# A change to a kernel

A Trainium2 kernel in raw Bass. Each change is traced through the code before it is run; then its result is given, and at the end why.

## The inputs

From the reference program:

~~~python
D_MODEL = 1024
BATCH = 1
SEQ = 256
DEPTH = 2
N_MIXERS = 2
N_CONV_LAYERS = (DEPTH + 1) // 2
N_SSD_LAYERS = DEPTH // 2
RMS_EPS = 1e-6
FFN_RESIDUAL_WEIGHT = 0.5
D_FF = 2816
SC_WIDTH = 3
SSD_EXPAND = 2
D_INNER = SSD_EXPAND * D_MODEL
SSD_HEAD_DIM = 64
SSD_HEADS = D_INNER // SSD_HEAD_DIM
SSD_GROUPS = 8
SSD_HPG = SSD_HEADS // SSD_GROUPS
D_STATE = 128
SSD_CONV_WIDTH = 4
SSD_CONV_DIM = D_INNER + 2 * SSD_GROUPS * D_STATE
SSD_IN_DIM = D_INNER + SSD_CONV_DIM + SSD_HEADS
SSD_CHUNK = 128
N_MEM = 256
XA_HEADS = 4
XA_HEAD_DIM = D_MODEL // XA_HEADS
kernel_name = "hybrid_shortconv_ssd_macaron_memxattn"
~~~

The reference program's inputs, by name, type and shape:

~~~text
x: float32 [1, 256, 1024]
mem: float32 [1, 256, 1024]
ffn_norm: float32 [2, 2, 1024]
ffn_w_gate_up: float32 [2, 2, 1024, 5632]
ffn_w_down: float32 [2, 2, 2816, 1024]
mix_norm: float32 [2, 1024]
conv_w_in: float32 [1, 1024, 3072]
conv_kernel: float32 [1, 3, 1024]
conv_w_out: float32 [1, 1024, 1024]
ssd_w_in: float32 [1, 1024, 6176]
ssd_conv_kernel: float32 [1, 4, 4096]
ssd_conv_bias: float32 [1, 4096]
ssd_dt_bias: float32 [1, 32]
ssd_a_log: float32 [1, 32]
ssd_d_skip: float32 [1, 32]
ssd_gate_norm: float32 [1, 2048]
ssd_w_out: float32 [1, 2048, 1024]
xa_norm: float32 [2, 1024]
xa_mem_norm: float32 [2, 1024]
xa_w_q: float32 [2, 1024, 1024]
xa_w_kv: float32 [2, 1024, 2048]
xa_w_o: float32 [2, 1024, 1024]
final_norm: float32 [1024]
~~~

## The kernel

This version passes the check below. Parts that the changes do not touch are left out, as marked.

~~~python
from contextlib import ExitStack
import numpy as np
import concourse.bass as bass
from concourse import mybir
F32 = mybir.dt.float32
F32R = mybir.dt.float32r
ALU = mybir.AluOpType
ACT = mybir.ActivationFunctionType
AX = mybir.AxisListType
P = 128
SEQ = 256
D_MODEL = 1024
# ... lines 13 to 18 left out
GROUPS = 8
HPG = 4
HD = 64
SSD_HEADS = GROUPS * HPG
CHUNK = 128
# ... lines 24 to 28 left out
UNIT_W = KT * P
DOWN_W = FT // 2 * P
SLOTS = 4
# ... lines 32 to 40 left out
C_DSKIP = C_ALOG + SSD_HEADS
C_EYE = C_DSKIP + SSD_HEADS
C_TRI = C_EYE + P
C_MASK = C_TRI + P
C_ALL = C_MASK + P
NORM_MIX0, NORM_XA0, NORM_MIX1, NORM_XA1, NORM_FINAL, NORM_MEM = 1, 2, 5, 6, 8, 9
PHASES = [
    ("gu0", 44, UNIT_W), ("down0", 16, DOWN_W), ("conv_in", 24, UNIT_W), ("conv_out", 8, UNIT_W),
    ("q0", 8, UNIT_W), ("k0", 8, UNIT_W), ("v0", 8, UNIT_W), ("o0", 8, UNIT_W),
    ("gu1", 44, UNIT_W), ("down1", 16, DOWN_W), ("gu2", 44, UNIT_W), ("down2", 16, DOWN_W),
    ("z", 16, UNIT_W), ("xbc", 32, UNIT_W), ("ssd_out", 16, UNIT_W),
    ("q1", 8, UNIT_W), ("k1", 8, UNIT_W), ("v1", 8, UNIT_W), ("o1", 8, UNIT_W),
    ("gu3", 44, UNIT_W), ("down3", 16, DOWN_W),
]
LAST_NORM = 8
def plan():
    first, uses, n, used = {}, {}, 0, [0] * 4
    for name, units, _ in PHASES:
        first[name], uses[name] = n, list(used)
# ... lines 60 to 64 left out
    return first, uses, n
def trunk(nc, x_t, mem_t, small, w_gu, w_down, w_conv_in, w_conv_out, w_z, w_xbc, w_dt, w_ssd_out,
          w_q, w_k, w_v, w_o, out_t):
    first, uses, n_units = plan()
# ... lines 69 to 71 left out
    with ExitStack() as ctx:
# ... lines 73 to 77 left out
        def f32_at(name, cols, offset):
            return nc.alloc_sbuf_tensor_at(name, [P, cols], F32, offset=offset)[:, :]
        def sem(name):
            return ctx.enter_context(nc.semaphore(name))
        x = sb("x", [P, KT, SEQ])
        h_hi, h_lo = sb("h_hi", [P, KT, SEQ], F32R), sb("h_lo", [P, KT, SEQ], F32R)
        (a_hi, a_hi_at), (a_lo, a_lo_at) = (sb_at(n, [P, FT, SEQ], F32R) for n in ("a_hi", "a_lo"))
        raw = sb("raw", [P, SLOTS, DOWN_W])
        w_hi, w_hi_at = zip(*(sb_at(f"w_hi{s}", [P, DOWN_W], F32R) for s in range(SLOTS)))
        w_lo, w_lo_at = zip(*(sb_at(f"w_lo{s}", [P, DOWN_W], F32R) for s in range(SLOTS)))
# ... lines 88 to 93 left out
        decay = nc.alloc_sbuf_tensor_at("decay", [P, GROUPS, 2, HPG * CHUNK], F32, offset=mark + (-mark) % 32)
# ... lines 95 to 103 left out
        m = over("m", [P, 2 * HPG * CHUNK])
        wdt = over("wdt", [P, KT, SSD_HEADS])
        assert at[0] <= nc.sbuf_base
        cst = sb("cst", [P, C_ALL])
        ones = sb("ones", [P, P])
        eye_r, mask_r = (sb(n, [P, P], F32R) for n in ("eye_r", "mask_r"))
        ssq, sq = sb("ssq", [P, SEQ]), sb("sq", [P, SEQ])
        root, var, rms, rms_k, rms_mem = sb("root", [P, SEQ]), sb("var", [P, SEQ]), sb("rms", [P, SEQ]), sb("rms_k", [P, SEQ]), sb("rms_mem", [P, SEQ])
        t1_all, t2_all, gate_all = (sb(n, [P, 2, SEQ]) for n in ("t1", "t2", "gate"))
        t1, t2, gate = ([t[:, i] for i in range(2)] for t in (t1_all, t2_all, gate_all))
        padded = sb("padded", [P, 4 + SEQ])
        acc = [sb(f"acc{i}", [P, SEQ]) for i in range(2)]
        pt_hi, pt_lo = a_hi[:, 16:18, :], a_lo[:, 16:18, :]
        tile = 4 * SEQ
        m = [m[:, :], f32_at("m1", 2 * HPG * CHUNK, a_hi_at + 16 * tile)]
        c_t = [f32_at(f"c_t{i}", SEQ, at_) for i, at_ in enumerate((a_hi_at + 20 * tile, a_hi_at + 21 * tile, a_lo_at + 20 * tile))]
        mx, neg_mx, tot, inv_tot = (sb(n, [P, 2]) for n in ("mx", "neg_mx", "tot", "inv_tot"))
        act_xbc = [raw[:, s, UNIT_W:UNIT_W + SEQ] for s in range(4)]
        b_nat = [f32_at(f"b_nat{i}", P, at_ + 4 * UNIT_W) for i, at_ in enumerate((w_hi_at[0], w_lo_at[0]))]
        state = f32_at("state", GW, w_hi_at[2] + 4 * UNIT_W)
        xn = sb("xn", [P, 2, GW])
        xd = sb("xd", [P, 2, GW])
        normed = [t[:, i] for t in (t1_all, t2_all, gate_all, xd) for i in range(2)]
        first_squares = [t[:, i] for t in (t1_all, t2_all) for i in range(2)]
        y_off, xs = t1
        y = [t2_all, sb("y1", [P, 2, GW])]
        sq_y, zs = sq, gate_all
        var_y, rms_y = sb("var_y", [P, 2]), sb("rms_y", [P, 2])
        rms_n, var_n, root_n, sum_y, root_y = (sb(n, [P, 2]) for n in ("rms_n", "var_n", "root_n", "sum_y", "root_y"))
        H = SSD_HEADS
        d = {n: sb("dt_" + n, [P, 2, H]) for n in ("sp", "nacum")}
        for i, n in enumerate(("x", "abs", "e", "u", "ln", "c", "inv", "da")):
            c0 = UNIT_W + SEQ + i % 2 * 2 * H
            d[n] = raw[:, i // 2, c0:c0 + 2 * H].rearrange("p (c h) -> p c h", c=2)
        a_exp, e_acum, dsd, rest = (sb(n, [P, H]) for n in ("a_exp", "e_acum", "dsd", "rest"))
        tri = cst[:, C_TRI:C_TRI + P]
        bank = [ctx.enter_context(nc.psum_tensor(f"bank{i}", [P, 512], F32)) for i in range(8)]
        mem_in, gain_in, cst_in, dt_in = sem("mem_in"), sem("gain_in"), sem("cst_in"), sem("dt_in")
        x_in = [sem(f"x_in{c}") for c in range(KT // 2)]
        square_ready = sem("square_ready")
        landed = [sem(f"landed{s}") for s in range(SLOTS)]
        hi_ready, lo_ready = sem("hi_ready"), sem("lo_ready")
        unit_done = sem("unit_done")
        evac = [sem(f"evac{b}") for b in range(4)]
        silu_ready = sem("silu_ready")
        ahi_ready, a_ready = sem("ahi_ready"), sem("a_ready")
        x_ready = sem("x_ready")
        hhi_ready, h_ready = sem("hhi_ready"), sem("h_ready")
        ssq_step, ss_done = sem("ssq_step"), sem("ss_done")
        consts = sem("consts")
# ... lines 154 to 160 stand in the diff
        pt_done, pthi_ready, pt_ready = sem("pt_done"), sem("pthi_ready"), sem("pt_ready")
        o_done, ohi_ready, o_ready = sem("o_done"), sem("ohi_ready"), sem("o_ready")
        dt_done, dt_x, dt_e, dt_u, dt_ln, dt_a = (sem(n) for n in ("dt_done", "dt_x", "dt_e", "dt_u", "dt_ln", "dt_a"))
        da_ready = sem("da_ready")
        acum_done, acum_ready, acum_exp, dsd_ready = sem("acum_done"), sem("acum_ready"), sem("acum_exp"), sem("dsd_ready")
        l_done, decay_ready = sem("l_done"), sem("decay_ready")
        normed_ready, conv_begun, xbc_ready, y_added = (sem(n) for n in ("normed_ready", "conv_begun", "xbc_ready", "y_added"))
        cb_done, bn_ready, m_ready = sem("cb_done"), sem("bn_ready"), sem("m_ready")
        xt_done, xn_ready, xd_ready, xs_ready = sem("xt_done"), sem("xn_ready"), sem("xd_ready"), sem("xs_ready")
        state_done, st_ready = sem("state_done"), sem("st_ready")
        yoff_ready, ysum_ready, rmsy_ready = sem("yoff_ready"), sem("ysum_ready"), sem("rmsy_ready")
        y_done, yo_done, zs_ready, y_ready, ysq_ready, yn_ready = (
            sem(n) for n in ("y_done", "yo_done", "zs_ready", "y_ready", "ysq_ready", "yn_ready"))
        yt_done, yhi_ready, yt_ready = sem("yt_done"), sem("yhi_ready"), sem("yt_ready")
        out_ready, out_landed = sem("out_ready"), sem("out_landed")
        def at_least(eng, s, value):
            if isinstance(value, int) and value <= 0:
                return
            eng.wait_ge(s, value)
        def gain(b, k):
            return cst[:, C_GAIN + b * KT + k:C_GAIN + b * KT + k + 1]
        def col(c0, i):
            return cst[:, c0 + i:c0 + i + 1]
        def bank_use(phase, t, banks=4):
            return t % banks, uses[phase][t % banks] + t // banks
        FFN_A = {0: 0, 1: FT + KT + KT, 2: 2 * FT + 2 * KT, 3: 3 * FT + 3 * KT}
        CONV_A, Q_A = FT, {0: FT + KT, 1: 3 * FT + 2 * KT}
        X_COUNT = {"down0": 0, "conv_out": KT, "down1": 2 * KT, "down2": 3 * KT, "down3": 4 * KT}
        OUT_NORM = {"down0": 1, "conv_out": 2, "o0": 3, "down1": 4, "down2": 5, "ssd_out": 6, "o1": 7, "down3": 8}
        SS_INDEX = {0: 0, "mem": 1, 1: 2, 2: 3, 3: 4, 4: 5, 5: 6, 6: 7, 7: 8, 8: 9}
        def ssq_count(b):
# ... lines 192 to 201 left out
        SSD_STEPS = 4 * (GROUPS + 3) + 2
        SSD_UNITS = 4 * GROUPS + KT
        block = ctx.enter_context(nc.Block())
        @block.sync
        def _(sp):
            sp.dma_start(cst[:, 0:C_CONVK], small[:, 0:C_CONVK]).then_inc(gain_in, 16)
            def load(n, src, i=0):
                at_least(sp, lo_ready, n - SLOTS + 1 + SLOTS * i)
                sp.dma_start(raw[:, n % SLOTS, 0:width[n]], src).then_inc(landed[n % SLOTS], 16)
            def load_x(c):
                sp.dma_start(x[:, 2 * c:2 * c + 2, :], x_t[:, 2 * c:2 * c + 2, :]).then_inc(x_in[c], 16)
            def load_phase(name, w, units):
                n0 = first[name]
# ... lines 215 to 221 left out
                if name == "gu0":
                    sp.dma_start(cst[:, C_CONVK:C_ALL], small[:, C_CONVK:C_ALL]).then_inc(cst_in, 16)
                    sp.dma_start(mem[:, :, :], mem_t).then_inc(mem_in, 16)
# ... lines 225 to 227 left out
                else:
                    with sp.Fori(1, units // SLOTS) as i:
# ... lines 230 to 232 left out
            whole = {"conv_in": w_conv_in, "conv_out": w_conv_out, "z": w_z, "xbc": w_xbc, "ssd_out": w_ssd_out}
            for name, units, _ in PHASES:
# ... lines 235 to 238 left out
                if name == "ssd_out":
                    sp.dma_start(mem[:, :, :], mem_t).then_inc(mem_in, 16)
                if name == "down1":
                    sp.dma_start(wdt[:, :, :], w_dt).then_inc(dt_in, 16)
            for k in range(KT):
                sp.wait_ge(out_ready, k + 1)
                sp.dma_start(out_t[:, k, :], a_out(k)).then_inc(out_landed, 16)
            sp.wait_ge(out_landed, 16 * KT)
        @block.scalar
        def _(act):
            def copy(out, in_, scale=1.0):
                return nc.scalar.activation(out, in_, ACT.Copy, scale=scale)
            def split(n, i=0):
# ... lines 252 to 255 left out
                at_least(act, unit_done, n - SLOTS + 1 + SLOTS * i)
                copy(w_hi[s][:, 0:width[n]], raw[:, s, 0:width[n]]).then_inc(hi_ready, 1)
# ... lines 258 to 260 left out
            def new_h(b, k):
                copy(h_hi[:, k, :], x[:, k, :], gain(b, k)).then_inc(hhi_ready, 1)
            def a_part(j, count, src, signal, i=None):
                act.wait_ge(*signal)
                copy(a_hi[:, j, :], src).then_inc(ahi_ready, 1)
            def ffn_unit(f, n, s, i, j_of, opening=False):
# ... lines 267 to 276 left out
                else:
                    copy(j_of(a_hi), t2[q][:, :]).then_inc(ahi_ready, 1)
# ... lines 279 to 299 left out
            def conv():
                n0 = first["conv_in"]
                for t in range(3 * KT):
# ... lines 303 to 305 left out
                    if t % 3 == 2:
                        b, use = bank_use("conv_in", t)
                        act.wait_ge(evac[b], use + 1)
                        copy(a_hi[:, t // 3, :], t2[t // 3 % 2][:, :]).then_inc(ahi_ready, 1)
                project_out("conv_out", 1)
            def attention(layer):
                n0 = first[f"q{layer}"]
                for s in range(24):
# ... lines 314 to 316 left out
                    for h in range(HEADS):
                        if s == 11 + 2 * h:
                            act.wait_ge(max_ready, HEADS * layer + h + 1)
                            for tt in range(2):
                                nc.scalar.activation(probs[h][:, tt, :], bank[5][:, tt * 256:tt * 256 + 256], ACT.Exp,
                                                     bias=neg_mx[:, tt:tt + 1], accum_out=tot[:, tt:tt + 1]).then_inc(exp_ready, 1)
                        if s == 19 + 2 * h:
                            o_part(layer, h)
                    if s < KT:
                        act.wait_ge(mem_val, KT * layer + s + 1)
                        copy(mn_hi[:, s, :], gate[s % 2][:, :]).then_inc(mem_hi, 1)
                        b, use = bank_use(f"q{layer}", s)
                        act.wait_ge(evac[b], use + 1)
                        copy(a_hi[:, KT + s, :], t2[s % 2][:, :]).then_inc(ahi_ready, 1)
                    elif s < 2 * KT:
                        act.wait_ge(unit_done, n0 + s + 1)
                        copy(k_hi[:, s - KT, :], bank[s % 4][:, 0:N_MEM]).then_inc(kv_hi, 1)
                    elif s % 2:
                        act.wait_ge(unit_done, n0 + s + 1)
                        c = (s - 2 * KT) // 2
                        for mt in range(2):
                            copy(v_hi[:, mt, c * 256:c * 256 + 256], bank[2 * (c % 2) + mt][:, 0:256]).then_inc(kv_hi, 1)
# ... lines 339 to 343 left out
            def pt_part(layer, h):
                act.wait_ge(pt_done, HEADS * layer + h + 1)
                at_least(act, o_done, HEADS * layer + h)
                copy(pt_hi[:, :, :], bank[6][:, 0:512].rearrange("p (a n) -> p a n", a=2)).then_inc(pthi_ready, 1)
            def o_part(layer, h):
                act.wait_ge(o_done, HEADS * layer + h + 1)
                copy(a_hi[:, 2 * h:2 * h + 2, :], bank[7][:, 0:512].rearrange("p (a n) -> p a n", a=2)).then_inc(ohi_ready, 1)
            def decays(l):
                g, c = l // 2, l % 2
                act.wait_ge(l_done, l + 1)
                for r in range(HPG):
                    hd = g * HPG + r
                    ins = nc.scalar.activation(decay[:, g, c, r * P:r * P + P], bank[5 + l % 2][:, r * P:r * P + P],
                                               ACT.Exp, bias=d["nacum"][:, c, hd:hd + 1])
                ins.then_inc(decay_ready, 1)
            def ssd():
                nz = first["z"]
                lcount = 0
                for s in range(16):
# ... lines 363 to 367 left out
                    if s == 1:
                        act.wait_ge(dt_x, 1)
                        nc.scalar.activation(d["e"][:, :, :], d["abs"][:, :, :], ACT.Exp, scale=-1.0).then_inc(dt_e, 1)
                        nc.scalar.activation(a_exp[:, :], cst[:, C_ALOG:C_ALOG + H], ACT.Exp).then_inc(dt_e, 1)
                        act.wait_ge(dt_u, 1)
                        nc.scalar.activation(d["ln"][:, :, :], d["u"][:, :, :], ACT.Ln).then_inc(dt_ln, 1)
                    if s % 2:
                        act.wait_ge(unit_done, nz + s + 1)
                        g = s // 2
                        for tt in range(2):
                            b = 2 * (g % 2) + tt
                            copy(z[:, tt, g * GW:g * GW + GW], bank[b][:, 0:GW], rms_n[:, tt:tt + 1]).then_inc(evac[b], 1)
                    if s == 2:
                        act.wait_ge(acum_ready, 2)
                        nc.scalar.activation(e_acum[:, :], d["nacum"][:, 1, :], ACT.Exp, scale=-1.0).then_inc(acum_exp, 1)
                        nc.scalar.activation(dsd[:, :], rest[:, :], ACT.Exp).then_inc(acum_exp, 1)
# ... lines 384 to 388 left out
                for k in range(KT):
                    act.wait_ge(normed_ready, k + 1)
                    copy(h_hi[:, k, :], normed[k]).then_inc(hhi_ready, 1)
                nx = first["xbc"]
                for t in range(SSD_STEPS):
                    G, q = divmod(t, 4)
                    if t < SSD_UNITS:
                        split(nx + t + AHEAD)
                    g = G - 4
                    if 0 <= g < GROUPS and q == 1:
                        act.wait_ge(yt_done, g + 1)
                        for u in range(2):
                            j = 2 * g + u
                            copy(a_hi[:, j, :], bank[5][:, u * SEQ:u * SEQ + SEQ], col(C_GATE, j)).then_inc(yhi_ready, 1)
                    if G < GROUPS:
                        act.wait_ge(unit_done, nx + t + 1)
                        at_least(act, xbc_ready, t - 1)
                        nc.scalar.activation(acc[t % 2][:, :], bank[q][:, 0:SEQ], ACT.Identity, bias=col(C_SSDB, t),
                                             scale=col(C_SSDK, 4 * t + 3)).then_inc(conv_begun, 1)
                    if 0 < t <= 4 * GROUPS:
                        silu_xbc(*divmod(t - 1, 4))
                    g = G - 2
                    if 0 <= g < GROUPS and q == 2:
                        act.wait_ge(state_done, g + 1)
                        at_least(act, yo_done, g)
                        copy(state, bank[4][:, 0:GW]).then_inc(st_ready, 1)
                    g = G - 1
                    if 0 <= g < GROUPS:
                        if q == 1:
                            act.wait_ge(cb_done, 2 * g + 2)
                            at_least(act, state_done, g - 1)
                            copy(b_nat[g % 2], bank[6][:, 256:384]).then_inc(bn_ready, 1)
                        if q == 2:
                            act.wait_ge(xt_done, g + 1)
                            at_least(act, y_done, g)
                            at_least(act, xs_ready, g)
                            copy(xn[:, :, :], bank[5][:, :].rearrange("p (a n) -> p a n", a=2)).then_inc(xn_ready, 1)
                            at_least(act, y_added, g)
                            for r in range(HPG):
                                ins = copy(xd[:, :, r * HD:r * HD + HD], bank[5][:, :].rearrange("p (a n) -> p a n", a=2)[:, :, r * HD:r * HD + HD],
                                           col(C_DSKIP, g * HPG + r))
                            ins.then_inc(xd_ready, 1)
                    g = G - 2
                    if 0 <= g < GROUPS:
                        if q == 1:
                            at_least(act, y_ready, g)
                            nc.scalar.activation(zs[:, :, :], z[:, :, g * GW:g * GW + GW], ACT.Silu).then_inc(zs_ready, 1)
                    g = G - 3
                    if 0 <= g < GROUPS and q == 1:
                        act.wait_ge(y_ready, g + 1)
                        for c in range(2):
                            if g or c:
# ... lines 441 to 447 left out
            def silu_xbc(G, q):
                b, use = bank_use("xbc", q)
                act.wait_ge(evac[b], use + G + 1)
                if q == 0:
                    at_least(act, cb_done, 2 * G)
                elif q == 1:
                    at_least(act, yo_done, G - 2)
                else:
                    at_least(act, xt_done, G)
                out = c_t[G % 3] if q == 1 else act_xbc[q]
# ... lines 458 to 471 left out
            copy(eye_r[:, :], cst[:, C_EYE:C_EYE + P]).then_inc(consts, 1)
            copy(mask_r[:, :], cst[:, C_MASK:C_MASK + P]).then_inc(consts, 1)
# ... lines 474 to 483 left out
        def _(dve):
            chain = [0]
            def step(ins):
                chain[0] += 1
                ins.then_inc(dve_step, 1)
                dve.wait_ge(dve_step, chain[0])
            def tt(out, a, b, op=ALU.mult):
                return nc.vector.tensor_tensor(out, a, b, op)
            def stt(out, a, scalar, b, op0=ALU.mult, op1=ALU.mult):
                return nc.vector.scalar_tensor_tensor(out=out, in0=a, scalar=scalar, in1=b, op0=op0, op1=op1)
            def rest_of(lo, value, hi):
                return tt(lo, value, hi.bitcast(F32), ALU.subtract)
# ... lines 496 to 501 left out
            def new_h(b, k):
                dve.wait_ge(hhi_ready, H_FIRST[b] + k + 1)
                stt(h_lo[:, k, :], x[:, k, :], gain(b, k), h_hi[:, k, :].bitcast(F32), op1=ALU.subtract).then_inc(h_ready, 1)
            def norm(b, out=None):
                dve.wait_ge(ss_done, SS_INDEX[b] + 1)
                out = (rms if out is None else out)[:, :]
                nc.vector.tensor_scalar(var[:, :], bank[4][:, 0:SEQ], 1.0 / D_MODEL, EPS, ALU.mult, ALU.add).then_inc(var_ready, 1)
                dve.wait_ge(root_ready, SS_INDEX[b] + 1)
                inverse_root(out, var[:, :], root[:, :])
            def inverse_root(out, v, root_v):
                step(nc.vector.reciprocal(out, root_v))
                step(tt(root_v, v, out))
                step(tt(root_v, root_v, out))
# ... lines 515 to 518 left out
            def ffn_unit(f, n, s, i, j, opening=False):
# ... lines 520 to 526 left out
                if not up:
                    at_least(dve, silu_ready, FT * f + j - 1)
                    tt(t1[q][:, :], bank[b][:, 0:SEQ], rms[:, :]).then_inc(evac[b], 1)
                else:
                    dve.wait_ge(silu_ready, FT * f + j + 1)
                    at_least(dve, a_ready, FFN_A[f] + j - 1)
                    tt(t2[q][:, :], bank[b][:, 0:SEQ], gate[q][:, :]).then_inc(evac[b], 1)
# ... lines 534 to 546 left out
            def project_out(phase, per_tile, banks, with_scale):
                n0 = first[phase]
                for k in range(KT):
# ... lines 550 to 553 left out
                    if with_scale:
                        tt(acc[k % 2][:, :], bank[b][:, 0:SEQ], rms_k[:, :]).then_inc(evac[b], 1)
                        dve.wait_ge(evac[b], use + 1)
                        tt(x[:, k, :], x[:, k, :], acc[k % 2][:, :], ALU.add).then_inc(x_ready, 1)
                    else:
                        tt(x[:, k, :], bank[b][:, 0:SEQ], x[:, k, :], ALU.add).then_inc(evac[b], 1)
# ... lines 560 to 565 left out
            def conv():
                n0 = first["conv_in"]
                for t in range(3 * KT):
# ... lines 569 to 575 left out
                    if q == 0:
                        tt(t1[0][:, :], bank[b][:, 0:SEQ], rms_k[:, :]).then_inc(evac[b], 1)
# ... lines 578 to 580 left out
                    elif q == 1:
                        tt(padded[:, 2:2 + SEQ], bank[b][:, 0:SEQ], t1[0][:, :]).then_inc(evac[b], 1)
                        split(n0 + t + AHEAD)
                        dve.wait_ge(evac[b], use + 1)
                        step(nc.vector.tensor_scalar(acc[0][:, :], padded[:, 0:SEQ], col(C_CONVK, 3 * j), None, ALU.mult))
                        for w in range(1, 3):
                            step(stt(acc[0][:, :], padded[:, w:w + SEQ], col(C_CONVK, 3 * j + w), acc[0][:, :], op1=ALU.add))
                    else:
                        at_least(dve, a_ready, CONV_A + j - 1)
                        tt(t2[j % 2][:, :], bank[b][:, 0:SEQ], acc[0][:, :]).then_inc(evac[b], 1)
# ... lines 591 to 593 left out
            def softmax_max(layer, h):
# ... lines 595 to 598 left out
                nc.vector.tensor_scalar(neg_mx[:, :], mx[:, :], -1.0, None, ALU.mult).then_inc(max_ready, 1)
            def softmax_norm(layer, h):
                dve.wait_ge(exp_ready, 2 * (HEADS * layer + h) + 2)
                step(nc.vector.reciprocal(inv_tot[:, :], tot[:, :]))
                for t in range(2):
                    nc.vector.tensor_scalar(probs[h][:, t, :], probs[h][:, t, :], inv_tot[:, t:t + 1], None,
                                            ALU.mult).then_inc(probs_ready, 1)
# ... lines 606 to 612 left out
            def attention(layer):
                n0 = first[f"q{layer}"]
                for s in range(24):
# ... lines 616 to 624 left out
                    if s < KT:
# ... lines 626 to 629 left out
                        stt(gate[s % 2][:, :], mem[:, s, :], gain(NORM_MEM + layer, s), rms_mem[:, :]).then_inc(mem_val, 1)
                        dve.wait_ge(unit_done, n0 + s + 1)
                        b, use = bank_use(f"q{layer}", s)
                        at_least(dve, a_ready, Q_A[layer] + s - 1)
                        tt(t2[s % 2][:, :], bank[b][:, 0:SEQ], rms_k[:, :]).then_inc(evac[b], 1)
# ... lines 635 to 650 left out
                            cols = slice(c * 256, c * 256 + 256)
                            rest_of(v_lo[:, mt, cols], bank[b][:, 0:256], v_hi[:, mt, cols]).then_inc(evac[b], 1)
                        if s > 16:
                            pt_part(layer, (s - 17) // 2)
                        split(n0 + s + AHEAD)
                    for h in range(HEADS):
                        if s == 11 + 2 * h:
                            softmax_norm(layer, h)
                o_part(layer, 3)
                project_out(f"o{layer}", 1, 4, False)
            def heads_over(t, g):
                return t[:, g * HPG:g * HPG + HPG].unsqueeze(2).broadcast_to((P, HPG, HD))
            def dt_chain():
                dve.wait_ge(dt_done, 1)
                for c in range(2):
                    step(stt(d["x"][:, c, :], bank[7][:, c * H:c * H + H], rms_n[:, c:c + 1],
                             cst[:, C_DTB:C_DTB + H], op1=ALU.add))
                stt(d["abs"][:, :, :], d["x"][:, :, :], -1.0, d["x"][:, :, :], op1=ALU.max).then_inc(dt_x, 1)
                dve.wait_ge(dt_e, 2)
                nc.vector.tensor_scalar(d["u"][:, :, :], d["e"][:, :, :], 1.0, None, ALU.add).then_inc(dt_u, 1)
                dve.wait_ge(dt_u, 1)
                step(stt(d["c"][:, :, :], d["u"][:, :, :], -1.0, d["e"][:, :, :], op0=ALU.add, op1=ALU.subtract))
                step(nc.vector.reciprocal(d["inv"][:, :, :], d["u"][:, :, :]))
                step(tt(d["c"][:, :, :], d["c"][:, :, :], d["inv"][:, :, :]))
                dve.wait_ge(dt_ln, 1)
                step(tt(d["c"][:, :, :], d["ln"][:, :, :], d["c"][:, :, :], ALU.subtract))
                step(stt(d["sp"][:, :, :], d["x"][:, :, :], 0.0, d["c"][:, :, :], op0=ALU.max, op1=ALU.add))
                for c in range(2):
                    ins = stt(d["da"][:, c, :], d["sp"][:, c, :], -1.0, a_exp[:, :])
                ins.then_inc(da_ready, 1)
            def acum_chain():
                dve.wait_ge(acum_done, 1)
                nc.vector.tensor_scalar(d["nacum"][:, :, :], bank[7][:, 64:64 + 2 * H].rearrange("p (c h) -> p c h", c=2),
                                        -1.0, None, ALU.mult).then_inc(acum_ready, 1)
                dve.wait_ge(acum_ready, 1)
                tt(rest[:, :], bank[7][:, 128:128 + H], d["nacum"][:, 0, :], ALU.add).then_inc(acum_ready, 1)
            def ssd():
                nz = first["z"]
                for s in range(16):
                    split(nz + s + AHEAD)
                    if s == 0:
                        norm(NORM_MIX1)
                        nc.vector.tensor_scalar(var_n[:, :], bank[4][:, 256:260].rearrange("p (a b) -> p a b", a=2)[:, :, 0],
                                                1.0 / D_MODEL, EPS, ALU.mult, ALU.add).then_inc(small_var_ready, 1)
# ... lines 695 to 700 left out
                    if s == 3:
                        dve.wait_ge(acum_exp, 2)
                        tt(dsd[:, :], dsd[:, :], d["sp"][:, 0, :]).then_inc(dsd_ready, 1)
                        dve.wait_ge(dsd_ready, 1)
                    if s >= 4 and s < 12:
                        k = s - 4
                        stt(normed[k], x[:, k, :], gain(NORM_MIX1, k), rms[:, :]).then_inc(normed_ready, 1)
# ... lines 708 to 711 left out
                nx = first["xbc"]
                for t in range(SSD_STEPS):
                    G, q = divmod(t, 4)
                    g = G - 4
                    if 0 <= g < GROUPS and q == 1:
                        dve.wait_ge(yhi_ready, 2 * g + 2)
                        for u in range(2):
# ... lines 719 to 726 stand in the diff
                        for w in range(3):
                            late = 3 - w
                            ins = stt(o[:, late:SEQ], bank[q][:, 0:SEQ - late], col(C_SSDK, 4 * t + w), o[:, late:SEQ], op1=ALU.add)
                            if w < 2:
# ... lines 731 to 742 stand in the diff
                    if 0 <= g < GROUPS and q == 2:
                        dve.wait_ge(xd_ready, g + 1)
                        at_least(dve, yt_done, g - 1)
                        dve.wait_ge(y_done, g + 1)
                        tt(y[g % 2][:, :, :], bank[7][:, :].rearrange("p (a n) -> p a n", a=2), xd[:, :, :], ALU.add).then_inc(y_added, 1)
                    g = G - 1
                    if 0 <= g < GROUPS:
                        if q == 1:
                            dve.wait_ge(bn_ready, g + 1)
                        if q in (1, 2):
                            c = q - 1
                            dve.wait_ge(decay_ready, 2 * g + 2)
                            at_least(dve, y_done, g - 1)
                            for r in range(HPG):
                                hd = g * HPG + r
                                ins = stt(m[g % 2][:, c * 512 + r * P:c * 512 + r * P + P], decay[:, g, c, r * P:r * P + P],
                                          d["sp"][:, c, hd:hd + 1], bank[6][:, c * P:c * P + P])
                            ins.then_inc(m_ready, 1)
                        if q == 2:
                            dve.wait_ge(xn_ready, g + 1)
# ... lines 763 to 774 stand in the diff
                    tt(x[:, k, :], bank[b][:, k // 4 * SEQ:k // 4 * SEQ + SEQ], x[:, k, :], ALU.add).then_inc(evac[b], 1)
                    split(nx + SSD_UNITS + k + AHEAD)
                    new_h(OUT_NORM["ssd_out"], k)
            nc.vector.memset(ones[:, :], 1.0).then_inc(ones_set, 1)
            step(nc.vector.memset(padded[:, 0:4], 0.0))
            dve.wait_ge(gain_in, 16)
            for k in range(KT):
                if k == 2:
# ... lines 783 to 799 left out
            for k in range(KT):
                stt(a_out(k), x[:, k, :], gain(NORM_FINAL, k), rms[:, :]).then_inc(out_ready, 1)
        @block.gpsimd
        def _(pool):
            steps = [0]
            chain = [0]
            def square_sum(src, k):
                if k == 0:
                    nc.gpsimd.tensor_tensor(ssq[:, :], src, src, ALU.mult).then_inc(ssq_step, 1)
                    steps[0] += 1
                    return
                nc.gpsimd.tensor_tensor(sq[:, :], src, src, ALU.mult).then_inc(ssq_step, 1)
# ... lines 812 to 841 left out
            def inverse_root_y():
                def step(ins, done=pool_step):
                    ins.then_inc(done, 1)
                    if done is pool_step:
                        chain[0] += 1
                        pool.wait_ge(pool_step, chain[0])
                r, v, w = rms_y[:, :], var_y[:, :], root_y[:, :]
                step(nc.gpsimd.tensor_scalar(v, sum_y[:, :], 1.0 / GW, EPS, ALU.mult, ALU.add))
                step(nc.gpsimd.tensor_scalar(r.bitcast(mybir.dt.int32), v.bitcast(mybir.dt.int32), -0.5, float(0x5f3759df), ALU.mult, ALU.add))
                for i in range(3):
                    step(nc.gpsimd.tensor_tensor(w, v, r, ALU.mult))
                    step(nc.gpsimd.tensor_tensor(w, w, r, ALU.mult))
                    step(nc.gpsimd.tensor_scalar(w, w, -0.5, 1.5, ALU.mult, ALU.add))
                    step(nc.gpsimd.tensor_tensor(r, w, r, ALU.mult), rmsy_ready if i == 2 else pool_step)
            def ssd():
                for t in range(SSD_STEPS):
                    G, q = divmod(t, 4)
                    g = G - 3
                    if 0 <= g < GROUPS and q == 2:
                        pool.wait_ge(ysq_ready, 2 * g + 2)
                        at_least(pool, yn_ready, 2 * g)
                        inverse_root_y()
                    g = G - 3
                    if 0 <= g < GROUPS and q == 0:
                        pool.wait_ge(yoff_ready, g + 1)
                        pool.wait_ge(y_added, g + 1)
                        nc.gpsimd.tensor_tensor(y[g % 2][:, 1, :], y[g % 2][:, 1, :], y_off, ALU.add).then_inc(ysum_ready, 1)
                        pool.wait_ge(ysum_ready, g + 1)
                        pool.wait_ge(zs_ready, g + 1)
                        nc.gpsimd.tensor_tensor(y[g % 2][:, :, :], y[g % 2][:, :, :], zs[:, :, :], ALU.mult).then_inc(y_ready, 1)
# ... lines 872 to 892 left out
        def _(pe):
            def mm(out, lhs, rhs, start, stop, check=False):
                return nc.tensor.matmul(out, lhs, rhs, start=start, stop=stop, skip_group_check=check)
            def three(out, lh, ll, rh, rl, start, stop, check=False):
                mm(out, lh, rh, start, False, check)
                mm(out, lh, rl, False, False, check)
                return mm(out, ll, rh, False, stop, check)
            def half(out, k):
                return out[:, k // 4 * SEQ:k // 4 * SEQ + SEQ]
            def unit(n, out, blocks, k0, r_hi, r_lo, start, stop, i=0, ready=None, check=False):
                s = n % SLOTS
                pe.wait_ge(lo_ready, n + 1 + SLOTS * i)
                for k in range(blocks):
# ... lines 906 to 908 left out
                    ins = three(out[:, 0:SEQ], w_hi[s][:, w], w_lo[s][:, w], r_hi[:, k0 + k, :], r_lo[:, k0 + k, :],
                                start and k == 0, stop and k == blocks - 1, check)
                ins.then_inc(unit_done, 1)
            def norm(b):
                pe.wait_ge(ssq_step, ssq_count(b))
                at_least(pe, var_ready, SS_INDEX[b])
                ins = mm(bank[4][:, 0:SEQ], ones[:, :], ssq[:, :], True, True)
                if b == NORM_MIX1:
                    for t in range(2):
                        ins = mm(bank[4][:, 256 + 2 * t:258 + 2 * t], ssq[:, t * P:t * P + P], ones[:, 0:2], True, True)
                ins.then_inc(ss_done, 1)
            def free(phase, t, banks=4, i=0):
                b, use = bank_use(phase, t, banks)
                at_least(pe, evac[b], use + i)
                return bank[b]
            def ffn(f):
                b = {0: 0, 1: 3, 2: 4, 3: 7}[f]
                n0, name = first[f"gu{f}"], f"gu{f}"
# ... lines 927 to 934 left out
                n0 = first[name]
# ... lines 936 to 1019 left out
            def output_tile(layer, t, k0, k1):
                n = first[f"o{layer}"] + t
# ... lines 1022 to 1024 left out
                for k in range(k0, k1):
# ... lines 1026 to 1028 left out
                    ins = three(bank[t % 4][:, 0:SEQ], w_hi[n % SLOTS][:, w], w_lo[n % SLOTS][:, w], a_hi[:, k, :], a_lo[:, k, :],
# ... lines 1030 to 1036 left out
            def decays(l):
                g, c = l // 2, l % 2
                at_least(pe, decay_ready, l - 1)
                out = bank[5 + l % 2]
                mm(out[:, :].rearrange("p (r n) -> p r n", r=HPG), eye_r[:, :], mask_r[:, :].unsqueeze(1).broadcast_to((P, HPG, CHUNK)), True, False, True)
                for r in range(HPG):
                    hd = g * HPG + r
                    ins = mm(out[:, r * P:r * P + P], d["da"][:, c, hd:hd + 1].broadcast_to((P, P)), tri, False, r == HPG - 1, True)
                ins.then_inc(l_done, 1)
            def ssd():
                nz = first["z"]
                lcount = 0
                for s in range(16):
# ... lines 1050 to 1056 left out
                    if s == 0:
                        norm(NORM_MIX1)
                        pe.wait_ge(dt_in, 16)
                        for t in range(2):
                            lt = slice(t * P, t * P + P)
                            for k in range(KT):
                                for part in (h_hi, h_lo):
                                    ins = mm(bank[7][:, t * H:t * H + H], part[:, k, lt].bitcast(F32), wdt[:, k, :],
                                             k == 0 and part is h_hi, k == KT - 1 and part is h_lo)
                        ins.then_inc(dt_done, 1)
                    if s == 2:
                        pe.wait_ge(da_ready, 1)
                        for cc in range(2):
                            mm(bank[7][:, 64 + cc * H:64 + cc * H + H], tri, d["da"][:, cc, :], True, True)
                        mm(bank[7][:, 128:128 + H], ones[:, :], d["da"][:, 0, :], True, True).then_inc(acum_done, 1)
# ... lines 1072 to 1075 left out
                nx = first["xbc"]
                for t in range(SSD_STEPS):
                    G, q = divmod(t, 4)
                    if G < GROUPS:
                        unit(nx + t, free("xbc", t), KT, 0, h_hi, h_lo, True, True, ready=(h_ready, H_EXTRA) if t == 0 else None)
                    elif t < SSD_UNITS:
                        k = t - 4 * GROUPS
# ... lines 1083 to 1085 left out
                    g = G - 1
                    if 0 <= g < GROUPS and q == 0:
                        pe.wait_ge(xbc_ready, 4 * g + 2)
                        at_least(pe, m_ready, 2 * g)
                        at_least(pe, bn_ready, g)
                        if g == 0:
                            pe.wait_ge(decay_ready, 16)
                        for c in range(2):
                            lc = slice(c * P, c * P + P)
                            ins = mm(bank[6][:, c * P:c * P + P], act_xbc[0][:, lc], c_t[g % 3][:, lc], True, True)
                        ins.then_inc(cb_done, 1)
                        nc.tensor.transpose(bank[6][:, 256:384], act_xbc[0][:, 0:P], cst[:, C_EYE:C_EYE + P]).then_inc(cb_done, 1)
                    g = G - 4
                    if 0 <= g < GROUPS and q == 0:
                        pe.wait_ge(yn_ready, 2 * g + 2)
                        pe.wait_ge(xn_ready, min(g + 3, GROUPS))
                        pe.wait_ge(xd_ready, min(g + 3, GROUPS))
                        for u in range(2):
                            for c in range(2):
                                ins = nc.tensor.transpose(bank[5][:, u * SEQ + c * P:u * SEQ + c * P + P],
                                                          y[g % 2][:, c, u * P:u * P + P], cst[:, C_EYE:C_EYE + P])
                        ins.then_inc(yt_done, 1)
                    g = G - 2
                    if 0 <= g < GROUPS and q == 1:
                        at_least(pe, y_added, g)
                        pe.wait_ge(bn_ready, g + 1)
                        pe.wait_ge(xs_ready, g + 1)
                        at_least(pe, yoff_ready, g)
                        pe.wait_ge(small_var_ready, 1)
                        mm(bank[4][:, 0:GW], b_nat[g % 2], xs, True, True).then_inc(state_done, 1)
                        pe.wait_ge(m_ready, 2 * g + 2)
                        pe.wait_ge(xn_ready, g + 1)
                        for c in range(2):
                            for r in range(HPG):
                                mc = slice(c * 512 + r * P, c * 512 + r * P + P)
                                xc = slice(r * HD, r * HD + HD)
                                ins = mm(bank[7][:, c * GW + r * HD:c * GW + r * HD + HD], m[g % 2][:, mc], xn[:, c, xc], True, True)
                        ins.then_inc(y_done, 1)
                    if 0 <= g < GROUPS and q == 3:
                        pe.wait_ge(st_ready, g + 1)
                        mm(bank[4][:, 256:512], c_t[g % 3][:, P:2 * P], state, True, True).then_inc(yo_done, 1)
                    g = G - 1
                    if 0 <= g < GROUPS and q == 1:
                        pe.wait_ge(xbc_ready, 4 * g + 4)
                        if g == 0:
                            pe.wait_ge(decay_ready, 16)
                        at_least(pe, yt_ready, 2 * (g - 2))
                        for c in range(2):
                            for u in range(2):
                                ins = nc.tensor.transpose(bank[5][:, c * 256 + u * P:c * 256 + u * P + P],
                                                          act_xbc[2 + u][:, c * P:c * P + P], cst[:, C_EYE:C_EYE + P])
                        ins.then_inc(xt_done, 1)
                for k in range(KT):
                    out = bank[k] if k < 4 else free("ssd_out", k)
                    unit(nx + SSD_UNITS + k, half(out, k), KT, KT, a_hi, a_lo, False, True,
                         ready=(yt_ready, 0) if k == 0 else None, check=True)
            pe.wait_ge(ones_set, 1)
# ... lines 1143 to 1149 stand in the diff
                     ready=(a_ready, CONV_A) if t == 0 else None)
            attention(0)
            ffn(1)
            ffn(2)
            ssd()
            attention(1)
            ffn(3)
# ... lines 1157 to 1169 left out
def _rows(v):
    return np.broadcast_to(v.reshape(1, -1), (P, v.size))
def kernel(**inputs):
# ... lines 1173 to 1176 left out
    conv_in = t["conv_w_in"][0].reshape(D_MODEL, 3, KT, P)[:, [1, 2, 0]].transpose(0, 2, 1, 3).reshape(D_MODEL, 3 * D_MODEL)
    ssd_in = t["ssd_w_in"][0]
    xbc = ssd_in[:, D_INNER:D_INNER + 4096].reshape(D_MODEL, 32, P)
    order = [i for g in range(GROUPS) for i in (16 + g, 24 + g, 2 * g, 2 * g + 1)]
# ... lines 1181 to 1191 left out
        np.eye(P, dtype=np.float32), upper, np.tril(np.full((P, P), MASKED, np.float32), -1)], axis=1)
    arrays = {
        "x_t": t["x"][0].T.reshape(KT, P, SEQ).transpose(1, 0, 2),
# ... lines 1195 to 1198 left out
        "w_conv_in": _units(conv_in),
# ... lines 1200 to 1212 left out
    out = nc.dram_tensor("out_t", (P, KT, SEQ), F32, kind="ExternalOutput").ap()
    trunk(nc, *args, out)
    got = run_bass_kernel_spmd(nc, [arrays], core_ids=[0]).results[0]["out_t"]
    return np.asarray(got).transpose(2, 1, 0).reshape(1, SEQ, D_MODEL)
~~~

## The check

Each version is built for the chip and then run in the instruction-level simulator with its race detector on. The run must end, and the outputs must be finite and agree with the reference within bounds. A version can fail by a data race, a semaphore race, a deadlock, NaN or inf, wrong values, a read of memory that it has not written, or a refusal by the build. The simulator fills memory that was never written with NaN and refuses most reads of bytes that still belong to an earlier tile.

## Change 1, to the kernel above

~~~diff
--- before.py
+++ after.py
@@ -154,7 +154,7 @@
         var_ready, root_ready = sem("var_ready"), sem("root_ready")
         small_var_ready, small_root_ready = sem("small_var_ready"), sem("small_root_ready")
         ones_set, pads_set = sem("ones_set"), sem("pads_set")
-        dve_step, act_step, pool_step = sem("dve_step"), sem("act_step"), sem("pool_step")
+        dve_step, pool_step = sem("dve_step"), sem("pool_step")
         mem_val, mem_hi, mem_lo = sem("mem_val"), sem("mem_hi"), sem("mem_lo")
         kv_hi = sem("kv_hi")
         s_done, max_ready, exp_ready, probs_ready = sem("s_done"), sem("max_ready"), sem("exp_ready"), sem("probs_ready")
@@ -719,8 +719,20 @@
                             j = 2 * g + u
                             stt(a_lo[:, j, :], bank[5][:, u * SEQ:u * SEQ + SEQ], col(C_GATE, j),
                                 a_hi[:, j, :].bitcast(F32), op1=ALU.subtract).then_inc(yt_ready, 1)
+                    g = G - 3
+                    if 0 <= g < GROUPS and q == 0:
+                        dve.wait_ge(yo_done, g + 1)
+                        at_least(dve, y_ready, g)
+                        tt(y_off.rearrange("p (r n) -> p r n", r=HPG),
+                           bank[4][:, 256:512].rearrange("p (r n) -> p r n", r=HPG), heads_over(e_acum, g)).then_inc(yoff_ready, 1)
                     if t < SSD_UNITS and q != 3:
                         split(nx + t + AHEAD)
+                    g = G - 3
+                    if 0 <= g < GROUPS and q == 3:
+                        dve.wait_ge(rmsy_ready, g + 1)
+                        for c in range(2):
+                            nc.vector.tensor_scalar(y[g % 2][:, c, :], y[g % 2][:, c, :], rms_y[:, c:c + 1], None,
+                                                    ALU.mult).then_inc(yn_ready, 1)
                     if G < GROUPS:
                         dve.wait_ge(conv_begun, t + 1)
                         o = acc[t % 2]
@@ -731,12 +743,6 @@
                                 step(ins)
                             else:
                                 ins.then_inc(evac[q], 1)
-                    g = G - 3
-                    if 0 <= g < GROUPS and q == 3:
-                        dve.wait_ge(rmsy_ready, g + 1)
-                        for c in range(2):
-                            nc.vector.tensor_scalar(y[g % 2][:, c, :], y[g % 2][:, c, :], rms_y[:, c:c + 1], None,
-                                                    ALU.mult).then_inc(yn_ready, 1)
                     if t < SSD_UNITS and q == 3:
                         split(nx + t + AHEAD)
                     g = G - 2
@@ -763,12 +769,6 @@
                             at_least(dve, state_done, g)
                             tt(xs.rearrange("p (r n) -> p r n", r=HPG),
                                xn[:, 0, :].rearrange("p (r n) -> p r n", r=HPG), heads_over(dsd, g)).then_inc(xs_ready, 1)
-                    g = G - 3
-                    if 0 <= g < GROUPS and q == 0:
-                        dve.wait_ge(yo_done, g + 1)
-                        at_least(dve, y_ready, g)
-                        tt(y_off.rearrange("p (r n) -> p r n", r=HPG),
-                           bank[4][:, 256:512].rearrange("p (r n) -> p r n", r=HPG), heads_over(e_acum, g)).then_inc(yoff_ready, 1)
                 for k in range(KT):
                     dve.wait_ge(unit_done, nx + SSD_UNITS + k + 1)
                     b, use = bank_use("ssd_out", k)
@@ -1143,7 +1143,6 @@
             ffn(0)
             pe.wait_ge(cst_in, 16)
             pe.wait_ge(consts, 2)
-            project_conv = first["conv_in"]
             project("conv_in", NORM_MIX0, 3 * KT)
             for t in range(KT):
                 unit(first["conv_out"] + t, free("conv_out", t), KT, 0, a_hi, a_lo, True, True,
~~~

### Trace

1. Hunks in order.
- Hunk 1: the semaphore `act_step` is no longer allocated.
- Hunk 2: in the DVE `ssd` loop, the `y_off` block (q == 0, g = G-3; reads `bank[4][:, 256:512]` and `e_acum`, writes `y_off` = `t1[0]`; waits `yo_done`, `y_ready`; increments `yoff_ready`) moves ahead of `split` and the conv taps. The `yn` block (q == 3, g = G-3; scales `y[g % 2]` by `rms_y`; waits `rmsy_ready`; increments `yn_ready`) moves ahead of the conv taps.
- Hunks 3 and 4: the old copies of those two blocks are removed.
- Hunk 5: the PE variable `project_conv` is removed.

2. Removed names. No printed line uses `act_step` or `project_conv`. Many lines of the ACT and PE blocks are left out, so a use there cannot be checked. On the printed lines both names are dead.

3. Variable `g`. The conv block indexes with `t`, `q`, `G`. The block after it resets `g = G - 2`. `heads_over(e_acum, g)` gets g = G-3 as before. The reassignment changes no index.

4. Can `dve.wait_ge(yo_done, g + 1)` at t = 4(g+3) need DVE work of step t? For g=0, t=12: PE increments `yo_done` at G=2, q=3, t=11. PE order per step is unit first, so this comes before `unit(nx+12)`.
- Its own wait `st_ready >= 1` comes from ACT at t=10, after `state_done >= 1` (PE t=9).
- PE up to t=11 needs `evac` of steps ≤ 7, splits issued earlier, and `xs_ready`, `m_ready` from t=5, 6.
- ACT up to t=10 needs DVE steps ≤ 10.

For g=4 it is t=28 against PE t=27. For g=7 it is t=40 against PE t=39, with `SSD_STEPS` = 46. Nothing from DVE step t is needed.

5. `at_least(dve, y_ready, g)` at t=4g+12. Pool gives `y_ready` = g at its step 4(g-1)+12. That needs `yoff_ready >= g` (DVE step t-4), `y_added >= g` (DVE at 4(g-1)+10) and `zs_ready >= g` (ACT at 4(g-1)+9). All come from earlier steps. For g=0 the wait is skipped by `value <= 0`.

6. Can `dve.wait_ge(rmsy_ready, g + 1)` at t=4g+15 need the conv taps of step t? For g=0, t=15.
- Pool's `inverse_root_y` at t=14 waits `ysq_ready >= 2`. The increment line is left out, inside the ACT block at q == 1, t=13, after `y_ready >= 1`.
- ACT up to t=13 needs `unit_done >= nx+14`, `evac` of step 12 through `silu_xbc`, and `yt_done` from PE's q == 0 step.
- Pool also waits `yn_ready >= 2g` from DVE step t-4.

All of it precedes step 15. The same offsets hold for g=7, t=43, where no conv block exists. No cycle forms.

7. PSUM bank 4 ordering. Did the old position supply a wait that the read of `bank[4][:, 256:512]` relied on? Among the other users of bank 4:
- PE state matmul for g at t=4g+9, covered because `yo_done` follows it. The Trainium skill, "PSUM — Partial Sum Buffer", states that matmuls complete in program order.
- ACT `copy(state, bank[4][:, 0:GW])` for g, finished before PE passes `st_ready >= g+1`, hence before `yo_done`.
- PE state matmul for g+1 at t=4g+13, gated by `at_least(pe, yoff_ready, g)` with its g equal to g+1.
- ACT copy for g+1, behind `state_done`.

The DVE read is fenced on both sides. The `ssd_out` units at t=32..39 use banks chosen on left-out lines; any ordering with them cannot be checked.

8. `y_off` WAR. The previous reader is Pool's add for g-1. `y_ready >= g` comes after `pool.wait_ge(ysum_ready, ...)`, so that read is complete. For g=0 at t=12, `t1[0]` was `normed[0]`, read by ACT's `h_hi` copy before the loop. DVE waited on `conv_begun >= 12` at t=11, which ACT issued later. `e_acum` is covered by `dve.wait_ge(acum_exp, 2)` at s == 3.

9. `y[g % 2]` in the `yn` block. The writer, Pool's multiply, is covered by the chain `y_ready` → ACT → `ysq_ready` → Pool → `rmsy_ready`. ACT's reads of `y` are covered by the same chain if `ysq_ready` sits on those instructions. The wait list moved with the block intact. The next reader, PE's transpose, waits `yn_ready >= 2g+2`. The next write of `rms_y` waits `yn_ready >= 2g+2`.

10. DVE neighbours. At q == 0 the `y_off` op is followed by `split` (weights) and taps on `acc[t % 2]`, all disjoint. At q == 3 the previous DVE ops are those of step t-1: `y_added` for g+1 writes `y[(g+1) % 2]`, the other buffer, and `xs` is `t1[1]`. No same-engine read-after-write arises. The `step` counter stays in emission order, since neither moved block calls `step`.

11. Semaphore counts. Each increment keeps one producer and the same order per semaphore, so `yoff_ready` = g+1 and `yn_ready` = 2g+2 mean the same instructions as before.

12. Weighing. Both blocks carry their waits along and depend only on earlier steps. The riskiest access is the earlier read of bank 4, closed by `dve.wait_ge(yo_done, g + 1)` before it and `at_least(pe, yoff_ready, g)` after it. The remaining risk is a hidden use of a removed name. The version should pass.

Verdict before the run: it passes the check (chance of passing: 88 in 100).

### Result

The version passed the check.

## Why change 1 passed

A near version failed with a data race:

~~~text
PsumBankConflict: PSUM bank conflict (core 0): PE WRITE(bank5) and the earlier DVE READ(bank5) both use PSUM bank 5, partitions 0-31, and nothing orders them: the earlier instruction is DVE instruction #892 and engine PE is only synchronized with DVE instructions through #890.
[cut]
~~~

From that version to this one (the hunks that bear on the fault; 8 others are left out):

~~~diff
--- before.py
+++ after.py
@@ -432,10 +429,4 @@
                                            col(C_DSKIP, g * HPG + r))
                             ins.then_inc(xd_ready, 1)
-                    g = G - 3
-                    if 0 <= g < GROUPS and q == 3:
-                        act.wait_ge(rmsy_ready, g + 1)
-                        at_least(act, yt_done, g)
-                        for c in range(2):
-                            copy(rms_diagonal[c], cst[:, C_EYE:C_EYE + P], rms_y[:, c:c + 1]).then_inc(yn_ready, 1)
                     g = G - 2
                     if 0 <= g < GROUPS:
@@ -735,4 +728,10 @@
                     if t < SSD_UNITS and q != 3:
                         split(nx + t + AHEAD)
+                    g = G - 3
+                    if 0 <= g < GROUPS and q == 3:
+                        dve.wait_ge(rmsy_ready, g + 1)
+                        for c in range(2):
+                            nc.vector.tensor_scalar(y[g % 2][:, c, :], y[g % 2][:, c, :], rms_y[:, c:c + 1], None,
+                                                    ALU.mult).then_inc(yn_ready, 1)
                     if G < GROUPS:
                         dve.wait_ge(conv_begun, t + 1)
@@ -1112,6 +1103,6 @@
                         for u in range(2):
                             for c in range(2):
-                                ins = mm(bank[5][:, u * SEQ + c * P:u * SEQ + c * P + P], y[g % 2][:, c, u * P:u * P + P],
-                                         rms_diagonal[c], True, True)
+                                ins = nc.tensor.transpose(bank[5][:, u * SEQ + c * P:u * SEQ + c * P + P],
+                                                          y[g % 2][:, c, u * P:u * P + P], cst[:, C_EYE:C_EYE + P])
                         ins.then_inc(yt_done, 1)
                     g = G - 2
~~~

The `yn` block that the change moves also guards PSUM bank 5. DVE reads `bank[5]` for group g-1 at t = 4g+13 (the `a_lo` ops that increment `yt_ready`), and PE overwrites it for group g at t = 4g+16.

For g ≤ 5, PE passes `at_least(pe, yt_ready, 2 * (g - 2))` at t = 4g+13, in the `xt_done` block of group g+2, where the wait value is 2g. For g = 6 and 7 that block no longer runs. The waits on `xn_ready` and `xd_ready` end at ACT's t = 34, too early, and whether the `lo_ready` wait in `unit` covers g = 6 depends on `AHEAD`, which is not printed. The printed wait that closes the gap is `pe.wait_ge(yn_ready, 2 * g + 2)`, which helps only because DVE increments `yn_ready` at t = 4g+15, after its reads. The move keeps the block at q == 3.

In the near version ACT incremented `yn_ready`, from the `rms_diagonal` copies. The hunks shown leave the wait and the reads unchanged, but the wait reached DVE only through ACT and Pool, short of the reads: PE was synchronized "through #890" and the read was #892. The pair is likely the write for g = 6 (t = 40, reads at t = 37) or g = 7 (t = 44, reads at t = 41).

The rule comes from the Trainium skill, "PSUM — Partial Sum Buffer": two engines on one bank and quadrant must be kept apart by a semaphore. That a DVE increment covers earlier DVE instructions is how the message counts; no chip run is shown.

The trace in hindsight. The forecast was right. Steps 4 to 7 decided it: both moved blocks wait only on earlier steps. Bank 5 was never examined. Step 9 took `yn_ready` as a guard of `y` and `rms_y` only, and step 12 ranked bank 4 riskiest, missing that `yn_ready` also fences bank 5 for group 7 and, as far as the printed lines show, group 6.

Step 6 is false in one place: "ACT up to t=13 needs ... `yt_done`". At t = 13, G - 4 = -1; ACT's first `yt_done` wait is at t = 17.

Steps 2, 6, 7 and 9 rested partly on left-out lines. The pass settles that the removed names had no live hidden use and that the `ssd_out` banks raise no conflict in the simulator.

To carry over. When a block that increments a semaphore moves in its engine's order or to another engine, list every earlier access on that engine that the waiter was relying on, PSUM bank reads included. Check the last trips of a staggered loop, where the other guarding blocks have stopped running.
